# A change to a kernel

A Trainium2 kernel in Tile. Each change is traced through the code before it is run; then its result is given, and at the end why.

## The inputs

From the reference program:

~~~python
D_MODEL = 1024
BATCH = 1
SEQ = 1024
DEPTH = 2
CTX_LEN = 256
GRID_W = 64
N_MIXERS = 3
HEAD_DIM = 64
N_HEADS = D_MODEL // HEAD_DIM
N_KV_HEADS = max(1, N_HEADS // 4)
NA_WIN_H = 8
NA_WIN_W = 16
NA_QCOLS = 16
NA_KCOLS = NA_QCOLS + NA_WIN_W
SWA_RADIUS = 128
Q_BLOCK = 128
ROPE_THETA = 10000.0
D_FF = ((8 * D_MODEL // 3 + 127) // 128) * 128
CONV_W = 3
RMS_EPS = 1e-6
NEG_INF = -1e30
N_LAYERS_NA = (DEPTH + N_MIXERS - 1) // N_MIXERS
N_LAYERS_SWA = (DEPTH + N_MIXERS - 2) // N_MIXERS
N_LAYERS_GA = (DEPTH + N_MIXERS - 3) // N_MIXERS
kernel_name = 'hybrid_na_swa_axial_gqa_convffn_trunk'
_drawn_inputs = setup_inputs
def setup_inputs(seed: int = 0) -> dict:
    key = jax.random.key(seed)
    ks = iter(jax.random.split(key, 32))
    d = D_MODEL
    qkv_na = d + 2 * N_HEADS * HEAD_DIM
    qkv_gqa = d + 2 * N_KV_HEADS * HEAD_DIM
    def nrm(shape, scale):
        return scale * jax.random.normal(next(ks), shape, jnp.float32)
    return {
        'x': nrm((BATCH, SEQ, d), 1.0),
        'c': nrm((BATCH, d), 1.0),
        'ctx': nrm((BATCH, CTX_LEN, d), 1.0),
        'c_ctx': nrm((d,), 1.0),
        'w_mod': nrm((DEPTH, d, 6 * d), 0.5 * d ** -0.5),
        'b_mod': nrm((DEPTH, 6 * d), 0.02),
        'g_attn': 1.0 + nrm((DEPTH, d), 0.02),
        'g_ffn': 1.0 + nrm((DEPTH, d), 0.02),
        'na_w_qkv': nrm((N_LAYERS_NA, d, qkv_na), d ** -0.5),
        'na_g_q': 1.0 + nrm((N_LAYERS_NA, HEAD_DIM), 0.02),
        'na_g_k': 1.0 + nrm((N_LAYERS_NA, HEAD_DIM), 0.02),
        'na_rpb': nrm((N_LAYERS_NA, N_HEADS, 2 * NA_WIN_H - 1, 2 * NA_WIN_W - 1), 0.5),
        'na_w_o': nrm((N_LAYERS_NA, d, d), d ** -0.5),
        'swa_w_qkv': nrm((N_LAYERS_SWA, d, qkv_gqa), d ** -0.5),
        'swa_g_q': 1.0 + nrm((N_LAYERS_SWA, HEAD_DIM), 0.02),
        'swa_g_k': 1.0 + nrm((N_LAYERS_SWA, HEAD_DIM), 0.02),
        'swa_sink': nrm((N_LAYERS_SWA, N_HEADS), 0.5),
        'swa_w_o': nrm((N_LAYERS_SWA, d, d), d ** -0.5),
        'ga_w_qkv': nrm((N_LAYERS_GA, d, qkv_gqa), d ** -0.5),
        'ga_g_q': 1.0 + nrm((N_LAYERS_GA, HEAD_DIM), 0.02),
        'ga_g_k': 1.0 + nrm((N_LAYERS_GA, HEAD_DIM), 0.02),
        'ga_w_o': nrm((N_LAYERS_GA, d, d), d ** -0.5),
        'ffn_w_up': nrm((DEPTH, d, 2 * D_FF), d ** -0.5),
        'ffn_conv_w': nrm((DEPTH, CONV_W, 2 * D_FF), CONV_W ** -0.5),
        'ffn_conv_b': nrm((DEPTH, 2 * D_FF), 0.02),
        'ffn_w_down': nrm((DEPTH, D_FF, d), D_FF ** -0.5),
    }
def setup_inputs(seed=0):
    import zlib
    import numpy as np
    out = dict(_drawn_inputs(seed))
    spreads = {}
    factors = {'g_attn': 8.0,
     'g_ffn': 6.342,
     'na_g_q': 8.0,
     'na_g_k': 8.0,
     'na_rpb': 6.385,
     'swa_g_q': 8.0,
     'swa_g_k': 8.0,
     'swa_sink': 8.0,
     'ffn_conv_b': 6.86}
    for name, (base, spread) in spreads.items():
        noise = np.random.default_rng([zlib.crc32(name.encode()), seed]).standard_normal(out[name].shape)
        drawn = base * np.exp(spread * noise) if base else spread * noise
        out[name] = jnp.asarray(drawn.astype(out[name].dtype))
    for name, factor in factors.items():
        out[name] = (out[name] * factor).astype(out[name].dtype)
    return out
~~~

## The kernel

This version passes the check below. Parts that the changes do not touch are left out, as marked.

~~~python
import math
from contextlib import ExitStack
import numpy as np
import concourse.bass as bass
import concourse.tile as tile
from concourse import mybir
from concourse.masks import make_identity
from concourse._compat import with_exitstack
F32 = mybir.dt.float32
F32R = mybir.dt.float32r
AF = mybir.ActivationFunctionType
ALU = mybir.AluOpType
AX = mybir.AxisListType
P = 128
D = 1024
KT = 8
T = 1024
TC = 256
NTOK = T + TC
NT = NTOK // P
H = 16
HP = 8
DH = 64
FF = 2816
FT = FF // P
NKV = 4
# ... lines 27 to 31 left out
    def __init__(self):
        self.jobs = []
    def add(self, gen, rank=0):
        self.jobs.append((rank, gen))
        self.jobs.sort(key=lambda j: j[0])
    def tick(self, n=1):
        for _ in range(n):
# ... lines 39 to 49 left out
class InOrder:
    on = False
    def __init__(self, tc, eng):
        self.tc, self.eng, self.last = tc, eng, None
    def __getattr__(self, name):
        f = getattr(self.eng, name)
        def call(*a, **k):
            r = f(*a, **k)
            if InOrder.on and self.last is not None:
                self.tc.add_manual_dep(r.ins, self.last, mybir.DependencyInfo(
# ... lines 60 to 67 left out
    def __init__(self, caps):
        self.caps = caps
        self.ops = []
        self.writer, self.readers = {}, {}
        self.turns = {}
        self.held = []
    def op(self, eng, dur, fn, reads=(), writes=(), key=0.0, acq=(), rel=()):
        engs = [(eng, dur)] if isinstance(eng, str) else list(zip(eng, dur))
        i = len(self.ops)
        deps = set()
        for r in reads:
            if r in self.writer:
                deps.add(self.writer[r])
            self.readers.setdefault(r, []).append(i)
        for w in writes:
            if w in self.writer:
                deps.add(self.writer[w])
            deps.update(self.readers.get(w, ()))
            self.writer[w], self.readers[w] = i, []
        deps.discard(i)
        turn = []
        for c in {(tag, tok[0]) for tag, tok, _ in acq}:
            turn.append((c, self.turns.get(c, 0)))
            self.turns[c] = turn[-1][1] + 1
        self.ops.append(dict(engs=engs, fn=fn, key=(key, i), deps=deps, acq=acq, rel=rel, turn=turn, w=list(writes)))
# ... lines 93 to 108 left out
        for tag, tok, uses in self.held:
            live[tag].append([tok, uses, 0.0])
        order = []
# ... lines 112 to 138 left out
        done = 0
# ... lines 140 to 204 left out
def trunk_kernel(ctx, tc, xperm, xseq, cc, wmod, bmod, gnorm, na_wqkv, na_gq, na_gk, na_bias, na_wo,
# ... lines 206 to 208 left out
    act, dve, pool, pe, dma = [InOrder(tc, e) for e in (nc.scalar, nc.vector, nc.gpsimd, nc.tensor, nc.sync)]
    cpool = ctx.enter_context(tc.tile_pool(name="const", bufs=1))
    tiny = ctx.enter_context(tc.tile_pool(name="tiny", bufs=2))
    hpool = ctx.enter_context(tc.tile_pool(name="hpool", bufs=2))
    rpool = ctx.enter_context(tc.tile_pool(name="rpool", bufs=3))
    wring = ctx.enter_context(tc.tile_pool(name="wring", bufs=WBUFS))
# ... lines 215 to 220 stand in the diff
    dve.memset(cpad, 0.0)
    dma.dma_start(cpad[:, :, 0:2], cc)
    idf = cpool.tile([P, P], F32, name="idf")
    make_identity(nc, idf)
# ... lines 225 to 234 left out
    modc = cpool.tile([P, 2, 2, 6, 8], F32, name="modc")
# ... lines 236 to 239 left out
    W = Weave()
    def split(dst_hi, dst_lo, src):
        act.activation(dst_hi, src, AF.Copy)
        dve.tensor_tensor(out=dst_lo, in0=src, in1=dst_hi.bitcast(F32), op=ALU.subtract)
    def mod_finish(l, v, acc, alloc):
# ... lines 245 to 248 left out
        for r in range(2):
            src = tp[:, :256].rearrange("p (s g q) -> p g s q", s=2, g=4)[:, :, :, r]
            dst = modc[:, l, r, v, :].rearrange("p (g s) -> p g s", s=2)
# ... lines 252 to 263 left out
    def mod_job(l, v, kt, alloc, wait):
        raw = rpool.tile([P, 1024], F32, tag="raw", name=f"wm{l}{v}{kt}")
        dma.dma_start(raw, wmod[l, kt * P:(kt + 1) * P, v * D:(v + 1) * D])
        for _ in range(wait):
            yield
        acc = alloc()
# ... lines 270 to 280 left out
    def rsqrt_gen(v, n, tag, res, wait=0):
# ... lines 282 to 285 left out
        for _ in range(1 + wait):
# ... lines 287 to 290 left out
    class Norm:
        def __init__(self, x, n, lw, alloc, alloc2=None):
            self.x, self.n, self.lw, self.alloc, self.alloc2 = x, n, lw, alloc, alloc2 or alloc
            self.acc = None
            self.sq = None
            self.done = 0
        def square(self, kt):
            n = self.n
            if kt > 0:
                if kt == 1:
                    self.acc = self.alloc()
                k = kt - 1
                g = k % 4
                pe.matmul(self.acc[32 * g:32 * g + 32, :n], ones[:, :32], self.sq[:, :n],
                          start=(k < 4), stop=(k >= 4), skip_group_check=True)
            if kt < KT:
                self.sq = self.lw.tile([P, 512], F32, tag="sq", name="sq", bufs=2)
                act.activation(self.sq[:, :n], self.x[:, kt, :], AF.Square)
# ... lines 309 to 332 left out
        def apply(self, l, r, which, hi, lo, t0, n):
            sl = slice(t0, t0 + n)
            pend = None
            for kt in range(KT + 1):
# ... lines 337 to 344 left out
                if pend is not None:
                    k, t = pend
                    dve.scalar_tensor_tensor(out=lo[:, k, sl], in0=t[:, :n], scalar=modc[:, l, r, 3 * which, k:k + 1],
                                             in1=hi[:, k, sl].bitcast(F32), op0=ALU.add, op1=ALU.subtract)
                    self.done = k + 1
                pend = nxt
                yield
    def h_tiles(nm, n):
        t = [[hpool.tile([P, KT, 512], F32R, tag=f"h{s}", name=f"{nm}{c}{s}", bufs=2) for s in ("hi", "lo")]
             for c in range(2)]
        if n == 3:
# ... lines 356 to 361 stand in the diff
    def t_pe(n):
        return max(n, 256) / 2400.0
    def t_dve(n):
        return 0.065 + n / 960.0
    def t_act(n):
        return 0.094 + n / 1200.0
    def t_actp(n):
        return 0.051 + n / 1200.0
    def t_pool(n):
        return 0.15 + n / 480.0
# ... lines 372 to 376 left out
    class Slabs:
        def __init__(self, src, engs):
            self.src, self.engs, self.w, self.raw = src, engs, {}, {}
        def load(self, i):
            raw = rpool.tile([P, 1024], F32, tag="raw", name="slab")
            dma.dma_start(raw[:, :768], self.src[i // 4, i % 4])
            self.raw[i] = raw
        def hi(self, i):
            self.w[i] = [a[:, :768] for a in w_pair()]
            act.activation(self.w[i][0], self.raw[i][:, :768], AF.Copy)
        def lo(self, i, e):
            hi, lo = self.w[i]
            ENG[e].tensor_tensor(out=lo, in0=self.raw[i][:, :768], in1=hi.bitcast(F32), op=ALU.subtract)
        def get(self, i):
            return [a.rearrange("p (k c) -> p k c", k=2) for a in self.w[i]]
        def ahead(self, n):
            self.n_ahead = n
            for i in range(n):
                self.load(i)
            for i in range(n):
                self.hi(i)
                self.lo(i, "pool" if i < 2 else "dve")
# ... lines 399 to 404 left out
    def plan_qkv_mm(sc, key, psa, h, tt, slabs, s, J, c0=0, hkey=None):
        hh, hl = h[tt // 4]
        sl = slice((tt % 4) * P, (tt % 4) * P + P)
        for kt in range(KT):
            def mm(e, kt=kt):
                if kt == 0:
                    J["acc"] = psa("mm", F32)
                wh, wl = [a[:, kt % 2, c0:384] for a in slabs.get(4 * s + kt // 2)]
                for i, (a, w) in enumerate(((hh, wh), (hl, wh), (hh, wl))):
                    pe.matmul(J["acc"][:, c0:384], a[:, kt, sl], w, start=(kt == 0 and i == 0),
                              stop=(kt == KT - 1 and i == 2))
# ... lines 416 to 420 left out
        I = J["id"]
# ... lines 422 to 452 left out
    def plan_su(sc, key, I, units, groups, psa, wk, reads, write, n_add):
        J = {}
        K = lambda *a: I + a
# ... lines 456 to 476 left out
        uses = [sum(1 for g in groups if any(u == k for _, _, us in g for u, _ in us)) for k in range(2)]
# ... lines 478 to 522 left out
        for gi, g in enumerate(groups):
# ... lines 524 to 536 left out
            def hi(e, gi=gi, cols=cols):
                J["hi", gi] = wk.tile([P, 512], F32R, tag="pthi", name="pthi", bufs=PTB)
                act.activation(J["hi", gi][:, :cols], J["pt", gi][:, :cols], AF.Copy)
            sc.op("act", t_actp(cols), hi, reads=[K("pt", gi)], writes=[K("hi", gi)], key=key,
                  acq=[("pthi", K("hi", gi), 2)])
            def lo(e, gi=gi, cols=cols):
                J["lo", gi] = wk.tile([P, 512], F32R, tag="ptlo", name="ptlo", bufs=PTB)
                dve.tensor_tensor(out=J["lo", gi][:, :cols], in0=J["pt", gi][:, :cols],
                                  in1=J["hi", gi][:, :cols].bitcast(F32), op=ALU.subtract)
            sc.op("dve", t_dve(cols), lo, reads=[K("pt", gi), K("hi", gi)], writes=[K("lo", gi)], key=key,
                  acq=[("ptlo", K("lo", gi), 1)], rel=[K("pt", gi), K("hi", gi)])
            for part in ("hi", "lo"):
# ... lines 549 to 555 left out
                sc.op("pe", len(g) * t_pe(256), pvm, reads=[K(part, gi)] + [vk for _, vk, _ in g], writes=[K("pv")], key=key,
                      acq=[("pv", K("pv"), 1)] if first == 0 else (),
                      rel=[K(part, gi)] + ([vk for _, vk, _ in g] if part == "lo" else []))
                first += len(g)
        def up(e):
            J["up"] = wk.tile([DH, 256], F32, tag="pvup", name="pvup", bufs=2)
            act.activation(J["up"], J["pv"][DH:P, :256], AF.Copy)
        sc.op("act", t_actp(256), up, reads=[K("pv")], writes=[K("up")], key=key, acq=[("pvup", K("up"), 1)])
# ... lines 564 to 569 stand in the diff
            tc.tile_pool(name="lw0", bufs=2, reuse_waits="tile") as lw, \
            tc.tile_pool(name="ps0", bufs=1, space=PS) as ps:
        norms = []
        xs = {}
        for c in (2, 0, 1):
            t0, n = CH[c]
# ... lines 576 to 581 left out
        for kt in range(KT):
# ... lines 583 to 587 left out
        def stats(c):
            nm = Norm(xs[c], CH[c][1], lw, lambda: ps.tile([P, 512], F32, tag=f"n{c}", name="nps", bufs=1))
# ... lines 590 to 594 left out
        for c in (2, 0, 1):
            W.add(stats(c))
            W.drain()
        for kt in range(KT):
            for v in range(2):
                mod_mm(accs[v], kt, raws[kt][:, v, :], kt == 0, kt == KT - 1)
        for v in range(2):
            sb = tiny.tile([P, 256], F32, tag="modsb", name="modsb0", bufs=2)
            act.activation(sb, accs[v][:, :256], AF.Copy)
            W.add(mod_finish(0, v, sb, lambda: ps.tile([P, 512], F32, tag="modt", name="modt", bufs=2)))
        W.drain()
        for c, nm in norms:
            W.add(nm.apply(0, int(c == 2), 0, h[c][0], h[c][1], 0, CH[c][1]))
            W.drain()
    fin = ph.enter_context(tc.tile_pool(name="fin0", bufs=1, reuse_waits="tile"))
    wk = ph.enter_context(tc.tile_pool(name="wk0", bufs=2, reuse_waits="tile"))
    ps = ph.enter_context(tc.tile_pool(name="psa0", bufs=1, space=PS, reuse_waits="tile"))
# ... lines 612 to 614 left out
    psa = ps_alloc(ps)
    SBUFS, PTB = 5, 2
# ... lines 617 to 620 left out
    dma.dma_start(gq, na_gq)
    dma.dma_start(gk, na_gk)
    gg = fin.tile([P, DH], F32, name="gg")
    dve.scalar_tensor_tensor(out=gg, in0=gq, scalar=DH ** -0.5, in1=gk, op0=ALU.mult, op1=ALU.mult)
    kkl = fin.tile([P, 2, T], F32R, name="kkl")
    kll = fin.tile([P, T], F32R, name="kll")
    def pair(a):
# ... lines 628 to 633 stand in the diff
    AHEAD, TAILT = 4, 3
    QA = (("dve", "pool"), (0.47, 1.1))
    QB = ("pool", 1.27)
    def plan_na_qkv(n):
        hp, tt = n // NT, ORDER[n % NT]
        key = n + QKEY
        I = ("q0", hp, tt)
        J = dict(id=I)
        K = lambda *a: I + a
        cx = tt >= 8
# ... lines 644 to 646 left out
            J["raw"] = wk.tile([P, 384], F32, tag="qraw", name="qraw", bufs=2)
# ... lines 648 to 661 left out
            ENG[e].tensor_tensor(out=vt[:, :, DH:P], in0=pair(J["raw"][:, 256:384]), in1=vt[:, :, 0:DH].bitcast(F32),
                                 op=ALU.subtract)
# ... lines 664 to 731 left out
    def plan_na_su(n):
        hp, i = divmod(n, 10)
        su, e = (4, 0, 1, 2, 3)[i // 2], i % 2
        key = n + LEAD
        f = F[hp]
        I = ("su0", hp, su, e)
        b = {0: 0, 1: 1, 3: 2}.get(su)
        if b is not None:
            def load(eng):
                b0, b1 = BSEG[b]
                t = wk.tile([P, 640], F32, tag="bias", name="bias", bufs=3)
                dma.dma_start(t[:, :b1 - b0], na_bias[2 * hp + e, :, b0:b1])
                bias[hp, e, b] = t
# ... lines 745 to 747 left out
        reads = [("kkc", hp), ("klc", hp)] + [("q", hp, 2 * su + k) for k in range(2)]
        for k in range(2):
            tt = 2 * su + k
            ch = NA_SEES[tt] if tt < 8 else ()
            def get(tt=tt, ch=ch):
                q = f["q"][tt]
                u = dict(q=q[:, e, :], qh=q[r, e, :], kkc=f["kkc"][:, e, :], klc=f["klc"][r, :], sink=None)
                if tt < 8:
                    ks = slice(ch[0] * P, (ch[-1] + 1) * P)
# ... lines 757 to 767 left out
        if su < 4:
# ... lines 769 to 774 left out
            if k0 + 2 < 8:
                g.append(val(k0 + 2) + ([(1, col(k0 + 1, k0 + 2))],))
            groups.append(g)
        ok = ("osb", hp, su)
        def write(sc, J, K):
            def add(eng):
                if e == 0:
# ... lines 782 to 791 stand in the diff
        key = 9 + 2 * n
        st = {}
        def load(e):
            st["raw"] = rpool.tile([P, 1024], F32, tag="raw", name="wm")
            dma.dma_start(st["raw"], wmod[0, kt * P:(kt + 1) * P, v * D:(v + 1) * D])
        I = ("mod", v, kt)
        sc.op("dma", 1.8, load, writes=[I + ("raw",)], key=key - 4, acq=[("raw", I + ("raw",), 1)])
        def mm(e):
            st["acc"] = psa("pt", F32)
            mod_mm(st["acc"], kt, st["raw"], True, True)
        sc.op("pe", 0.503, mm, reads=[I + ("raw",)], writes=[I + ("acc",)], key=key, acq=[("pt", I + ("acc",), 1)],
              rel=[I + ("raw",)])
        def add(e):
            if kt == 0:
                mod_sum[0, v] = tiny.tile([P, 256], F32, tag="modsb", name="modsb", bufs=2)
                dve.tensor_copy(mod_sum[0, v], st["acc"][:, :256])
            else:
                dve.tensor_tensor(out=mod_sum[0, v], in0=mod_sum[0, v], in1=st["acc"][:, :256], op=ALU.add)
        sc.op("dve", t_dve(256), add, reads=[I + ("acc",)], writes=[("modsum", v)], key=key, rel=[I + ("acc",)])
        if kt == KT - 1:
# ... lines 812 to 818 left out
            sc.op("dve", 0.4, fin_, reads=[("modt", v)], writes=[("modc", v)], key=key, rel=[("modt", v)])
    for hp in range(HP):
        for j in range(4):
            slabs.plan(sc, 4 * hp + j, NT * hp + QKEY, NT)
        for k in range(NT):
            plan_na_qkv(NT * hp + k)
        for k in range(10):
# ... lines 826 to 835 stand in the diff
        lw = ph.enter_context(tc.tile_pool(name=f"lw{l + 1}", bufs=2, reuse_waits="tile"))
        ps = ph.enter_context(tc.tile_pool(name=f"psf{l}", bufs=2, space=PS, reuse_waits="tile"))
        def ps_u(nm):
            return ps.tile([P, 2, 512], F32, tag="u", name=nm, bufs=2)
        def ps_dn():
            return ps.tile([P, 512], F32, tag="dn", name="dn", bufs=2)
        def ps_uc():
            return ps.tile([P, 512], F32, tag="uc", name="uc", bufs=1)
# ... lines 844 to 850 stand in the diff
            if ft < FT:
                pos["a", ft] = len(srcs)
                srcs.append(w_up[l, ft])
            if ft > 0 and ft != FT - 1:
                pos["d", ft - 1] = len(srcs)
                srcs.append(w_down[l, ft - 1])
            if ft < FT:
                pos["g", ft] = len(srcs)
                srcs.append(w_up[l, ft + FT])
# ... lines 860 to 867 stand in the diff
                raw = rpool.tile([P, 1024], F32, tag="raw", name="wraw")
                dma.dma_start(raw, srcs[i])
                wst[i] = raw
                cnt["dma"] += 1
        def w_split(i):
            while cnt["split"] <= min(i, len(srcs) - 1):
                j = cnt["split"]
                w_dma(j + 1)
                a, b = w_pair()
                split(a, b, wst[j])
                wst[j] = (a, b)
# ... lines 879 to 915 stand in the diff
            if h2[c] is None:
                if c < 2:
                    h2[c] = [hpool.tile([P, KT, 512], F32R, tag=f"h{s}", name=f"h2{l}{s}", bufs=2) for s in ("hi", "lo")]
                else:
                    h2[c] = [hpool.tile([P, KT, 256], F32R, tag=f"hc{s}", name=f"h2c{s}", bufs=1) for s in ("hi", "lo")]
            nm.square(KT)
# ... lines 922 to 931 stand in the diff
                m = 0
                for kt in range(KT):
                    ks = slice(kt * P, (kt + 1) * P)
                    for w, o in ((whi, ot[c][0]), (whi, ot[c][1]), (wlo, ot[c][0])):
                        pe.matmul(acc[:, 0, :n], w[:, ks], o[:, kt, :], start=(m == 0), stop=(m == 23))
                        m += 1
                    if kt == 1 and dt > 0:
                        dve.scalar_tensor_tensor(out=X[c][:, dt - 1, :], in0=pacc[:, 0, :n],
                                                 scalar=modc[:, l, int(c == 2), 2, dt - 1:dt], in1=X[c][:, dt - 1, :],
# ... lines 941 to 946 stand in the diff
                        W.tick()
                pacc = acc
                i += 1
            dve.scalar_tensor_tensor(out=X[c][:, KT - 1, :], in0=pacc[:, 0, :n],
                                     scalar=modc[:, l, int(c == 2), 2, KT - 1:KT], in1=X[c][:, KT - 1, :],
                                     op0=ALU.mult, op1=ALU.add)
            nm.square(KT - 1)
# ... lines 954 to 956 left out
        def up_mm(st, part, c, k0):
            whi, wlo = wst[pos["ag"[part], st["ft"]]]
            acc = st["u", part][:, c, :] if c < 2 else st["uc"][:, part * 256:part * 256 + 256]
            for k in (k0, k0 + 1):
                assert nms[c].done > k
                ks = slice(k * P, (k + 1) * P)
# ... lines 963 to 965 left out
        def conv_gen(st, part, which):
            ft = st["ft"]
            w = cv[:, l, ft + part * FT, :]
            if ("U", part) not in st:
                st["U", part] = gp.tile([P, NTOK], F32, tag=f"u{part}", name=f"u{part}", bufs=1)
# ... lines 971 to 976 left out
            for tap, d in ((0, -1), (2, 1)):
                for acc, t0, n in segs:
                    for a in range(0, n, CONV_STEP):
                        lo, hi = max(a, -d), min(a + CONV_STEP, n - max(d, 0))
# ... lines 981 to 1007 left out
        def down_evac(acc, fts, dt, c):
            t0, n = chunks[c]
# ... lines 1010 to 1017 left out
        def down(fts, dt, c):
            t0, n = chunks[c]
            acc = ps_dn()
            ds = slice(dt * P, (dt + 1) * P)
            for ft in fts:
                assert (ft, c) in ready, (l, ft, c, ready)
                whi, wlo = wst[pos["d", ft]]
                hi, lo = G[ft]
# ... lines 1026 to 1030 left out
        def flush():
            while dq:
                down_evac(*dq.pop(0))
        todo = []
        mods = list(mods)
        mi = 0
        nticks = 0
        w_split(pos["g", 0])
# ... lines 1039 to 1045 stand in the diff
                order = [(0, 2), (1, 2), (0, 0), (0, 1), (1, 0), (1, 1)]
            half = len(order) // 2
            for oi, (part, c) in enumerate(order):
                if ("u", part) not in st:
                    st["u", part] = ps_u("u")
                if c == 2 and "uc" not in st:
                    st["uc"] = ps_uc()
                for k0 in range(0, KT, 2):
# ... lines 1054 to 1058 left out
                    if k0 == 2:
                        if oi == 0:
                            w_split(pos["g", ft])
                        elif oi == half:
                            w_split(pos["a", ft + 1] if ft + 1 < FT else pos["d", ft])
                    if k0 == 6 and oi == half - 1 and ft > 0:
                        pass
                    if mods and ft > 0 and nticks % 9 == 0:
# ... lines 1067 to 1073 stand in the diff
        e, f = FT - 2, FT - 1
        pend = [((e, f), 2), ((e, f), 0), ((e, f), 1)] if nch == 3 else [((e,), 0), ((f,), 0), ((e, f), 1)]
        while todo:
            down(*todo.pop(0))
            W.tick()
        w_split(pos["d", FT - 1])
        if tail:
            tail()
        for fts, c in pend:
            nm = after(X, c, lw, (ps_uc, ps_misc if c == 0 else lambda: ps_u("nps")[:, 0, :]), "norm") if fts[-1] == f and after else None
# ... lines 1084 to 1093 left out
        W.drain()
        return ph, X
    h = sums1 = None
    def after0(X, c, lw, alloc, what):
# ... lines 1098 to 1100 left out
        def gen(nm):
# ... lines 1102 to 1108 left out
                sums1 = rpool.tile([P, 1024], F32, tag="raw", name="sums1")
# ... lines 1110 to 1114 left out
            if c == 0:
                t0 = CH[c][0]
# ... lines 1117 to 1131 left out
    for k in range(2):
        dma.dma_start(rc[:, :, k, :], rope_c)
        dma.dma_start(rs[:, :, k, :], rope_s)
        pool.tensor_tensor(out=rc[:, :, k, :], in0=rc[:, :, k, :],
                           in1=gqk[:, k, :].unsqueeze(1).to_broadcast([P, 8, DH]), op=ALU.mult)
        for a, b in ((0, 32), (32, 0)):
# ... lines 1138 to 1144 stand in the diff
    wk = ph.enter_context(tc.tile_pool(name="wk1", bufs=2, reuse_waits="tile"))
    ps = ph.enter_context(tc.tile_pool(name="psa1", bufs=1, space=PS, reuse_waits="tile"))
    psa = ps_alloc(ps)
    kkl1 = fin.tile([P, T], F32R, name="kkl1")
# ... lines 1149 to 1154 stand in the diff
        K = lambda *a: ("n1",) + a
        key = -100
        for k in range(KT):
            sc.op("x", HREADY / KT, lambda e: None, writes=[("h1", 0, k)], key=key)
        def mp(e):
            B["mp"] = psa("pt", F32)
# ... lines 1161 to 1192 left out
            def load(e, j=j):
                B["x", j] = rpool.tile([P, 1024], F32, tag="raw", name="x1")
                dma.dma_start(B["x", j], x_dram[:, KT * n + 2 * j * n:KT * n + 2 * (j + 1) * n])
# ... lines 1196 to 1212 left out
    def plan_sw_qkv(n):
        g, tt = n // NT, ORDER[n % NT]
        key = n / NT * 16 + QKEY1
        odd = g % 2
        lat = tt < 8
        I = ("q1", g, tt)
        J = dict(id=I)
        K = lambda *a: I + a
# ... lines 1221 to 1224 left out
            J["raw"] = wk.tile([P, 384], F32, tag="qraw", name="qraw", bufs=2)
# ... lines 1226 to 1238 left out
            ENG[e].tensor_tensor(out=vt[:, DH:P], in0=J["raw"][:, 320:384], in1=vt[:, 0:DH].bitcast(F32), op=ALU.subtract)
# ... lines 1240 to 1299 left out
        def kev(e):
            if tt == ORDER[0]:
                f["kkc"] = fin.tile([P, TC], F32R, tag="kkc", name="kkc", bufs=2)
            dst = kkl1[:, tt * P:(tt + 1) * P] if lat else f["kkc"][:, (tt - 8) * P:(tt - 7) * P]
# ... lines 1304 to 1310 left out
        if lat:
            def trq(e):
                J["pt"] = psa("pt", F32R)
                for i in range(4):
                    pe.transpose(J["pt"][:, i * P:(i + 1) * P], J["st"][:, i, :], idr)
            sc.op("pe", 0.22, trq, reads=[K("qh"), K("ql")], writes=[K("pt")], key=key, acq=[("pt", K("pt"), 1)],
                  rel=[K("st")])
            def qev(e):
# ... lines 1319 to 1324 stand in the diff
        key = n + LEAD1
        f = F1[g]
        lo, hi = max(j - 1, 0), min(j + 1, 7)
        ks = slice(lo * P, (hi + 1) * P)
        odd = g % 2
        I = ("su1", g, j, pr)
        units = []
        for k in range(2):
# ... lines 1333 to 1338 left out
            units.append(dict(nl=(hi - lo + 1) * P, sink=1, get=get, mask_key=[], rel_c=[("q", g, j), ("kkc", g)],
                              rel_l=[("q", g, j)]))
        reads = [("q", g, j), ("kkc", g), ("kl", odd, 8)]
        reads += [("kk", t) for t in range(lo, hi + 1)] + [("kl", odd, t) for t in range(lo, hi + 1)]
        lst = [(8, 0), (9, P)] + [(b, TC + (b - lo) * P) for b in range(lo, hi + 1)]
        lst = [(lambda t=t: f["v"][t], ("v", g, t), [(0, c), (1, c)]) for t, c in lst]
        ok = ("osb", g, j // 4, pr)
# ... lines 1346 to 1360 stand in the diff
        sc.hold("w", ("w", i), NT)
    plan_norm1()
    for g in range(NKV):
        for j in range(4):
            if 4 * g + j >= slabs.n_ahead:
                slabs.plan(sc, 4 * g + j, 16 * g + QKEY1 if g else -200, NT)
        for k in range(NT):
# ... lines 1368 to 1377 stand in the diff
    r = np.arange(16)
    for kb in (0, 1, 2, 6, 7):
        qr, qc = np.repeat(r, 8), np.tile(np.arange(8), 16) + kb * 8
        kr = np.concatenate([np.repeat(r, 8) for _ in NA_SEES[kb]])
# ... lines 1382 to 1384 left out
        ok = (kr >= rs[:, None]) & (kr < rs[:, None] + 8) & (kc >= cs[:, None]) & (kc < cs[:, None] + 16)
# ... lines 1386 to 1397 left out
def _lay_x(x, ctx):
    parts = []
    for a in (x[:512], x[512:], ctx):
        parts.append(a.T.reshape(KT, P, -1).transpose(1, 0, 2).reshape(P, -1))
    return np.ascontiguousarray(np.concatenate(parts, axis=1))
# ... lines 1403 to 1405 left out
def layout(i):
    i = {k: np.asarray(v) for k, v in i.items()}
    x, cx = i["x"][0], i["ctx"][0]
# ... lines 1409 to 1448 left out
def build(arrays):
    import concourse.bacc as _bacc
    nc = _bacc.Bacc("TRN2", target_bir_lowering=False, num_devices=1, dynamic_dma_scratch_size=64)
    args = [nc.dram_tensor(f"in_{n}_dram", arrays[n].shape, mybir.dt.from_np(arrays[n].dtype), kind="ExternalInput").ap()
            for n in _INS]
    args.append(nc.dram_tensor("out_0_dram", (P, KT, T), F32, kind="ExternalOutput").ap())
# ... lines 1455 to 1464 left out
~~~

## The check

Each version is built for the chip and then run in the instruction-level simulator with its race detector on. The run must end, and the outputs must be finite and agree with the reference within bounds. A version can fail by a data race, a semaphore race, a deadlock, NaN or inf, wrong values, a read of memory that it has not written, or a refusal by the build. The simulator fills memory that was never written with NaN and refuses most reads of bytes that still belong to an earlier tile. Tile gives a tile its slot at its first write; tiles of one tag take their slots in the order in which the code first writes them, while other ready work may be reordered; a deadlock over slots is found when the kernel is built.

## Change 1, to the kernel above

~~~diff
--- before.py
+++ after.py
@@ -215,6 +215,7 @@
     dpool = ctx.enter_context(tc.tile_pool(name="dram", bufs=1, space=bass.MemoryType.DRAM))
     o_dram = [dpool.tile([HP, P, NTOK], F32, name="o_dram0"), dpool.tile([HP, P, T], F32, name="o_dram1")]
     x_dram = dpool.tile([P, KT * T], F32, name="x_dram")
+    c_dram = dpool.tile([P, KT * TC], F32, name="c_dram")
     def w_pair():
         return [wring.tile([P, 1024], F32R, tag=t, name=t) for t in ("whi", "wlo")]
     cpad = cpool.tile([P, KT, 32], F32, name="cpad")
@@ -356,6 +357,7 @@
             t.append([hpool.tile([P, KT, 256], F32R, tag=f"hc{s}", name=f"{nm}c{s}", bufs=1) for s in ("hi", "lo")])
         return t
     CH = [(0, 512), (512, 512), (1024, 256)]
+    WG0, WG1 = 5, 5
     CONV_STEP, CONV_YIELD = 1024, True
     ORDER = (8, 9, 0, 1, 2, 3, 4, 5, 6, 7)
     ENG = dict(pe=pe, act=act, dve=dve, pool=pool, dma=dma)
@@ -564,6 +566,64 @@
         write(sc, J, K)
     WL0 = (("dve", "pool"), (0.87, 1.75))
     WL1 = ("pool", 1.75)
+    class Pair:
+        def __init__(self, tiles):
+            self.tiles = tiles
+        def __getitem__(self, i):
+            p, k, t = i
+            return self.tiles[k // 4][p, k % 4, t]
+    class Oproj:
+        def __init__(self, sc, l, c, n, psa, gate, c_gate, w_gate):
+            self.sc, self.l, self.c, self.n, self.psa, self.gate, self.c_gate, self.w_gate = sc, l, c, n, psa, gate, c_gate, w_gate
+            self.ot, self.acc, self.w, self.raw = {}, {}, {}, {}
+        def o_tiles(self, c):
+            if c not in self.ot:
+                if c == 2:
+                    self.ot[2] = [hpool.tile([P, KT, 256], F32R, tag=f"hc{s}", name=f"oc{s}", bufs=1) for s in ("hi", "lo")]
+                else:
+                    for k in range(2):
+                        self.ot[k] = [hpool.tile([P, KT, 512], F32R, tag=f"h{s}", name=f"o{k}{s}", bufs=2)
+                                      for s in ("hi", "lo")]
+            return self.ot[c]
+        def split(self, c, name, n, src, dst, key, reads, rel):
+            sc = self.sc
+            def hi(e):
+                act.activation(dst(self.o_tiles(c)[0]), src(), AF.Copy)
+            def lo(e):
+                ENG[e].tensor_tensor(out=dst(self.ot[c][1]), in0=src(), in1=dst(self.ot[c][0]).bitcast(F32), op=ALU.subtract)
+            g = self.c_gate if c == 2 else self.gate
+            sc.op("act", t_act(n), hi, reads=reads + g, writes=[("oh",) + name], key=key, rel=rel)
+            sc.op(("pool", "dve"), (t_pool(n), t_dve(n)), lo, reads=reads + [("oh",) + name], writes=[("ol",) + name], key=key,
+                  rel=rel)
+        def weights(self, i, src, key, uses):
+            sc = self.sc
+            def load(e):
+                self.raw[i] = rpool.tile([P, 1024], F32, tag="raw", name="woraw")
+                dma.dma_start(self.raw[i], src)
+            def hi(e):
+                self.w[i] = w_pair()
+                act.activation(self.w[i][0], self.raw[i], AF.Copy)
+            def lo(e):
+                ENG[e].tensor_tensor(out=self.w[i][1], in0=self.raw[i], in1=self.w[i][0].bitcast(F32), op=ALU.subtract)
+            r = ("woraw", i)
+            sc.op("dma", 1.8, load, reads=self.w_gate, writes=[r], key=key, acq=[("raw", r, 2)])
+            sc.op("act", t_act(1024), hi, reads=[r], writes=[("woh", i)], key=key, acq=[("w", ("wo", i), uses)], rel=[r])
+            sc.op(("pool", "dve"), (2.28, 1.13), lo, reads=[r, ("woh", i)], writes=[("wol", i)], key=key, rel=[r])
+        def project(self, dt, key, parts, evac):
+            sc, n = self.sc, self.n
+            I = ("oa", dt)
+            for kt in range(KT):
+                def mm(e, kt=kt):
+                    if kt == 0:
+                        self.acc[dt] = self.psa("mm", F32)
+                    ks = slice(kt * P, (kt + 1) * P)
+                    hi, lo = self.ot[self.c]
+                    for i, (w, o) in enumerate(((0, hi), (0, lo), (1, hi))):
+                        pe.matmul(self.acc[dt][:, :n], self.w[dt][w][:, ks], o[:, kt, :], start=(kt == 0 and i == 0),
+                                  stop=(kt == KT - 1 and i == 2))
+                sc.op("pe", 3 * t_pe(n), mm, reads=[("woh", dt), ("wol", dt)] + parts[kt] + self.gate, writes=[I], key=key,
+                      acq=[("mm", I, 1)] if kt == 0 else (), rel=[("wo", dt)])
+            evac(dt, I)
     ph = ExitStack()
     slabs = Slabs(na_wqkv, WL0)
     with tc.tile_pool(name="x0", bufs=1, reuse_waits="tile") as xp, \
@@ -628,6 +688,9 @@
         return a.rearrange("p (e d) -> p e d", d=DH)
     F = {}
     sc = Sched(CAPS)
+    op0 = Oproj(sc, 0, 2, TC, psa, [("q0", HP - 1, tt, "acc") for tt in range(NT)],
+                [("q0", HP - 1, tt, "acc") for tt in (8, 9)], [("q0", HP - 1, WG0, "acc")])
+    OKEY = 1000
     LEAD, QKEY = 6.0, 0.0
     LEAD1, QKEY1 = 7.0, 0.0
     HREADY, NREADY = 10.0, 2.0
@@ -782,10 +845,20 @@
                     f["o", su] = wk.tile([P, 256], F32, tag="osb", name="osb", bufs=2)
                 dve.tensor_tensor(out=f["o", su][e * DH:(e + 1) * DH], in0=J["pv"][0:DH, :256], in1=J["up"], op=ALU.add)
             sc.op("dve", t_dve(256), add, reads=[K("up"), K("pv")], writes=[ok], key=key,
-                  acq=[("osb", ok, 1)] if e == 0 else (), rel=[K("pv"), K("up")])
-            if e == 1:
+                  acq=[("osb", ok, 1 if hp < HP - 1 else 2 if su == 4 else 4)] if e == 0 else (), rel=[K("pv"), K("up")])
+            if e == 0:
+                return
+            if hp < HP - 1:
                 sc.op("dma", 0.6, lambda eng: dma.dma_start(o_dram[0][hp, :, su * 256:(su + 1) * 256], f["o", su]),
-                      reads=[ok], key=key, rel=[ok])
+                      reads=[ok], writes=[("od", hp, su)], key=key, rel=[ok])
+            elif su == 4:
+                op0.split(2, (2, hp), 256, lambda: f["o", su], lambda a: a[:, hp, :], key, [ok], [ok])
+            else:
+                for c in range(2):
+                    op0.split(c, (c, hp, su), 128,
+                              lambda c=c: f["o", su].rearrange("p (k r c) -> p r k c", k=2, r=16)[:, 8 * c:8 * c + 8],
+                              lambda a: a[:, hp, :].rearrange("p (r k c) -> p r k c", r=8, k=8)[:, :, 2 * su:2 * su + 2],
+                              key, [ok], [ok])
         plan_su(sc, key, I, units, groups, psa, wk, reads, write, 1)
     def plan_mod(n):
         v, kt = 2 + n // 8, n % 8
@@ -826,10 +899,51 @@
             plan_na_su(10 * hp + k)
     for n in range(32):
         plan_mod(n)
+    def plan_oproj0():
+        C = {}
+        for j, (a, b) in enumerate(((0, 4), (4, 7))):
+            def load(e, j=j, a=a, b=b):
+                C[j] = rpool.tile([P, 4, TC], F32, tag="raw", name="craw")
+                dma.dma_start(C[j][:, :b - a], o_dram[0][a:b, :, T:].rearrange("k p t -> p k t"))
+            sc.op("dma", 1.8, load, reads=[("od", k, 4) for k in range(a, b)] + op0.gate, writes=[("craw", j)], key=OKEY + j,
+                  acq=[("raw", ("craw", j), 2)])
+            op0.split(2, (2, "j", j), 256 * (b - a), lambda j=j, n=b - a: C[j][:, :n], lambda x, a=a, b=b: x[:, a:b, :],
+                      OKEY + j, [("craw", j)], [("craw", j)])
+        parts = [[(x, 2, "j", int(k > 3)) for x in ("oh", "ol")] for k in range(7)] + [[(x, 2, 7) for x in ("oh", "ol")]]
+        xin = {}
+        def evac(dt, I):
+            def load(e):
+                xin[dt] = wk.tile([P, 384], F32, tag="qraw", name="cx", bufs=2)
+                dma.dma_start(xin[dt][:, :TC], xseq[:, KT * T + dt * TC:KT * T + (dt + 1) * TC])
+            xk = ("cx", dt)
+            sc.op("dma", 0.6, load, reads=[("q0", HP - 1, ORDER[-1], "raw")], writes=[xk], key=OKEY + dt, acq=[("qraw", xk, 1)])
+            def add(e):
+                dve.scalar_tensor_tensor(out=xin[dt][:, :TC], in0=op0.acc[dt][:, :TC], scalar=modc[:, 0, 1, 2, dt:dt + 1],
+                                         in1=xin[dt][:, :TC], op0=ALU.mult, op1=ALU.add)
+            sc.op("dve", t_dve(TC), add, reads=[I, ("modc", 2), xk], writes=[xk], key=OKEY + dt, rel=[I])
+            sc.op("dma", 0.6, lambda e: dma.dma_start(c_dram[:, dt * TC:(dt + 1) * TC], xin[dt][:, :TC]), reads=[xk],
+                  writes=[("cd", dt)], key=OKEY + dt, rel=[xk])
+        for dt in range(KT + 1):
+            op0.weights(dt, na_wo[dt % KT], OKEY + dt, KT)
+            if dt < KT:
+                op0.project(dt, OKEY + dt, parts, evac)
+        R = {}
+        for kt in range(HP - 1):
+            def load(e, kt=kt):
+                R[kt] = rpool.tile([P, T], F32, tag="raw", name="oraw")
+                dma.dma_start(R[kt], o_dram[0][kt, :, :T])
+            r = ("oraw", kt)
+            sc.op("dma", 1.8, load, reads=[("od", kt, su) for su in range(4)] + op0.gate, writes=[r], key=OKEY + 0.5 + kt,
+                  acq=[("raw", r, 4)])
+            for c in range(2):
+                op0.split(c, (c, kt), 512, lambda c=c, kt=kt: R[kt].rearrange("p (k r c) -> p r k c", k=8, r=16)[:, 8 * c:8 * c + 8],
+                          lambda a, kt=kt: a[:, kt, :].rearrange("p (r k c) -> p r k c", r=8, k=8), OKEY + 0.5 + kt, [r], [r])
+    plan_oproj0()
     print('L0 model', sc.run())
     ph.close()
-    def proj_ffn(l, chunks, last, mods, after, tail=None):
+    def proj_ffn(l, chunks, last, mods, after, tail, opj, done_x):
         nch = len(chunks)
+        ot, done = opj.ot, opj.c
         ph = ExitStack()
         gp = ph.enter_context(tc.tile_pool(name=f"gp{l}", bufs=2, reuse_waits="tile"))
         xpool = ph.enter_context(tc.tile_pool(name=f"xf{l}", bufs=1, reuse_waits="tile"))
@@ -844,7 +958,7 @@
         def ps_misc():
             return ps.tile([P, 512], F32, tag="misc", name="misc", bufs=1)
         wo = (na_wo, sw_wo)[l]
-        srcs = [wo[dt] for _ in range(nch) for dt in range(KT)]
+        srcs = [wo[dt] for _ in range(nch - 1) for dt in range(KT)]
         n_wo = len(srcs)
         pos = {}
         for ft in range(FT + 1):
@@ -860,8 +974,8 @@
             if ft == FT - 1:
                 pos["d", ft - 1] = len(srcs)
                 srcs.append(w_down[l, ft - 1])
-        wst = {}
-        cnt = dict(dma=0, split=0)
+        wst = {0: opj.w[KT]}
+        cnt = dict(dma=1, split=1)
         def w_dma(upto):
             while cnt["dma"] < min(upto, len(srcs)):
                 i = cnt["dma"]
@@ -879,37 +993,22 @@
                 cnt["split"] += 1
             w_dma(i + 3)
         X = []
+        w_dma(2)
         for c, (t0, n) in enumerate(chunks):
+            if c in done_x:
+                X.append(done_x[c])
+                continue
             x = xpool.tile([P, KT, n], F32, name=f"x{l}_{c}")
             X.append(x)
-        ot = h_tiles(f"o{l}", nch)
-        def x_load(c):
+        todo_x = [(c, k) for c in range(min(nch, 2)) if c not in done_x for k in range(0, KT, 2)]
+        def x_load(c, k):
             t0, n = chunks[c]
-            dma.dma_start(X[c], (xseq, x_dram)[l][:, KT * t0:KT * (t0 + n)].rearrange("p (k t) -> p k t", k=KT))
-        def o_load(kt):
-            raw = rpool.tile([P, T], F32, tag="raw", name="oraw")
-            dma.dma_start(raw, o_dram[l][kt, :, :T])
-            for c in range(2):
-                hi, lo = ot[c][0][:, kt, :], ot[c][1][:, kt, :]
-                if l == 0:
-                    src = raw.rearrange("p (k r c) -> p r k c", k=8, r=16)[:, 8 * c:8 * c + 8]
-                    hi, lo = [a.rearrange("p (r k c) -> p r k c", r=8, k=8) for a in (hi, lo)]
-                else:
-                    src = raw[:, 512 * c:512 * (c + 1)]
-                split(hi, lo, src)
-        w_dma(1)
-        for kt in range(KT):
-            o_load(kt)
-            if kt == 1:
-                x_load(0)
-                w_split(0)
-        x_load(1)
-        if nch == 3:
-            x_load(2)
-            for k in range(0, KT, 4):
-                raw = rpool.tile([P, 4, TC], F32, tag="raw", name="oraw")
-                dma.dma_start(raw, o_dram[l][k:k + 4, :, T:].rearrange("k p t -> p k t"))
-                split(ot[2][0][:, k:k + 4, :], ot[2][1][:, k:k + 4, :], raw)
+            src = c_dram if c == 2 else (xseq, x_dram)[l][:, KT * t0:KT * (t0 + n)]
+            dma.dma_start(X[c][:, k:k + 2, :], src[:, k * n:(k + 2) * n].rearrange("p (k t) -> p k t", k=2))
+        x_load(*todo_x.pop(0))
+        for k in range(0, KT, 2):
+            if nch == 3:
+                x_load(2, k)
         h2 = [None] * 3
         nms = {}
         def finish_norm(nm, c):
@@ -922,10 +1021,22 @@
             yield
             yield from nm.rstd()
             yield from nm.apply(l, int(c == 2), 1, h2[c][0], h2[c][1], 0, chunks[c][1])
+        def norm_done(c):
+            nm = nms[c]
+            for k in range(0, KT, 2):
+                nm.square(k)
+                nm.square(k + 1)
+                yield
+            yield from finish_norm(nm, c)
+        for c in range(nch):
+            nms[c] = Norm(X[c], chunks[c][1], lw, ps_uc, ps_misc)
+        W.add(norm_done(done))
         i = 0
         for c in range(nch):
+            if c == done:
+                continue
             n = chunks[c][1]
-            nm = nms[c] = Norm(X[c], n, lw, ps_uc, ps_misc)
+            nm = nms[c]
             for dt in range(KT):
                 whi, wlo = wst[i]
                 acc = ps_u("oacc")
@@ -941,6 +1052,8 @@
                                                  op0=ALU.mult, op1=ALU.add)
                     if kt == 2:
                         w_split(i + 1)
+                        if todo_x:
+                            x_load(*todo_x.pop(0))
                     if kt == 4 and dt > 0:
                         nm.square(dt - 1)
                     if kt % 2:
@@ -1039,7 +1152,7 @@
         for ft in range(FT):
             st = dict(ft=ft)
             if ft == 0:
-                order = [(p, c) for c in range(nch) for p in range(2)]
+                order = [(p, c) for c in ((0, 2, 1) if nch == 3 else (0, 1)) for p in range(2)]
             else:
                 order = [(p, c) for p in range(2) for c in range(nch)]
             if ft == FT - 1 and nch == 3:
@@ -1067,7 +1180,7 @@
                         W.add(mod_job(*mods.pop(0), ps_misc, 8))
                 if ft == FT - 1 and c > 0:
                     W.add(conv_gen(st, part, (c - 1,)))
-                elif ft < FT - 1 and c == nch - 1:
+                elif ft < FT - 1 and all(p != part for p, _ in order[oi + 1:]):
                     W.add(conv_gen(st, part, range(nch - 1)))
                 if oi == half - 1 and ft > 0 and ft < FT - 1:
                     todo += [((ft - 1,), dt, c2) for dt in range(KT) for c2 in range(nch)]
@@ -1138,7 +1251,7 @@
             pool.tensor_tensor(out=rs[:, :, k, a:a + 32], in0=rs[:, :, k, a:a + 32],
                                in1=gqk[:, k, b:b + 32].unsqueeze(1).to_broadcast([P, 8, 32]), op=ALU.mult)
     slabs = Slabs(sw_wqkv, WL1)
-    ph, X = proj_ffn(0, CH, False, [(1, v, kt) for v in range(6) for kt in range(KT)], after0, lambda: slabs.ahead(AHEAD))
+    ph, X = proj_ffn(0, CH, False, [(1, v, kt) for v in range(6) for kt in range(KT)], after0, lambda: slabs.ahead(AHEAD), op0, {})
     ph.close()
     ph = ExitStack()
     fin = ph.enter_context(tc.tile_pool(name="fin1", bufs=1, reuse_waits="tile"))
@@ -1149,6 +1262,8 @@
     kl2 = fin.tile([P, NTOK], F32R, name="kl2")
     F1 = {}
     sc = Sched(CAPS)
+    op1 = Oproj(sc, 1, 0, 512, psa, [("q1", NKV - 1, tt, "acc") for tt in range(NT)], [],
+                [("q1", NKV - 1, WG1, "acc")])
     def plan_norm1():
         B = dict()
         nt, n = 4, 512
@@ -1319,6 +1434,7 @@
                 q = f["q"][tt] = fin.tile([P, 4, P], F32R, tag="q", name="q", bufs=8)
                 copy(e, q.rearrange("p a b -> p (a b)"), J["pt"].bitcast(F32))
             sc.op("act", t_actp(512), qev, reads=[K("pt")], writes=[qk], key=key, acq=[("q", qk, 8)], rel=[K("pt")])
+    O = {}
     def plan_sw_su(n):
         g, i = divmod(n, 16)
         j, pr = i // 2, i % 2
@@ -1346,15 +1462,20 @@
         def write(sc, J, K):
             def add(e):
                 if j % 4 == 0:
-                    f["o", pr] = wk.tile([P, 512], F32, tag="osb", name="osb", bufs=2)
+                    f["o", pr] = O[j // 4, pr] = wk.tile([P, 512], F32, tag="osb", name="osb", bufs=2)
                 for k in range(2):
                     dve.tensor_tensor(out=f["o", pr][k * DH:(k + 1) * DH, (j % 4) * P:(j % 4 + 1) * P],
                                       in0=J["pv"][0:DH, k * P:(k + 1) * P], in1=J["up"][:, k * P:(k + 1) * P], op=ALU.add)
             sc.op("dve", 2 * t_dve(128), add, reads=[K("up"), K("pv")], writes=[ok], key=key,
-                  acq=[("osb", ok, 1)] if j % 4 == 0 else (), rel=[K("pv"), K("up")])
-            if j % 4 == 3:
-                sc.op("dma", 0.6, lambda e: dma.dma_start(o_dram[1][2 * g + pr, :, (j - 3) * P:(j + 1) * P], f["o", pr]),
-                      reads=[ok], key=key, rel=[ok])
+                  acq=[("osb", ok, 1 if g < NKV - 1 else 2)] if j % 4 == 0 else (), rel=[K("pv"), K("up")])
+            if j % 4 < 3:
+                return
+            kt = 2 * g + pr
+            if g < NKV - 1:
+                sc.op("dma", 0.6, lambda e: dma.dma_start(o_dram[1][kt, :, (j - 3) * P:(j + 1) * P], f["o", pr]),
+                      reads=[ok], writes=[("od", kt, j // 4)], key=key, rel=[ok])
+            else:
+                op1.split(j // 4, (j // 4, kt), 512, lambda: O[j // 4, pr], lambda a: a[:, kt, :], key, [ok], [ok])
         plan_su(sc, key, I, units, [lst[i:i + 2] for i in range(0, len(lst), 2)], psa, wk, reads, write, 2)
     sc.hold("raw", "sums1", 1)
     for i in range(slabs.n_ahead):
@@ -1368,10 +1489,41 @@
             plan_sw_qkv(NT * g + k)
         for k in range(16):
             plan_sw_su(16 * g + k)
+    def plan_oproj1():
+        xt = [None, None]
+        for k in range(2):
+            def load(e, k=k):
+                xt[k] = hpool.tile([P, 4, 512], F32, tag=("hchi", "hclo")[k], name=f"x1_{k}", bufs=1)
+                dma.dma_start(xt[k].rearrange("p k t -> p (k t)"), x_dram[:, 2048 * k:2048 * (k + 1)])
+            sc.op("dma", 3.2, load, reads=op1.gate, writes=[("xc", k)], key=OKEY + k)
+        def evac(dt, I):
+            def add(e):
+                x = xt[dt // 4][:, dt % 4, :]
+                dve.scalar_tensor_tensor(out=x, in0=op1.acc[dt], scalar=modc[:, 1, 0, 2, dt:dt + 1], in1=x,
+                                         op0=ALU.mult, op1=ALU.add)
+            sc.op("dve", t_dve(512), add, reads=[I, ("xc", dt // 4)], writes=[("x", dt)], key=OKEY + dt, rel=[I])
+        R = {}
+        for kt in range(6):
+            def load(e, kt=kt):
+                R[kt] = rpool.tile([P, T], F32, tag="raw", name="oraw")
+                dma.dma_start(R[kt], o_dram[1][kt])
+            r = ("oraw", kt)
+            sc.op("dma", 1.8, load, reads=[("od", kt, k) for k in range(2)] + op1.gate, writes=[r], key=OKEY - 6 + kt,
+                  acq=[("raw", r, 4)])
+            for c in range(2):
+                op1.split(c, (c, kt), 512, lambda c=c, kt=kt: R[kt][:, 512 * c:512 * (c + 1)], lambda a, kt=kt: a[:, kt, :],
+                          OKEY - 6 + kt + 100 * c, [r], [r])
+        parts = [[(x, 0, kt) for x in ("oh", "ol")] for kt in range(KT)]
+        for dt in range(KT + 1):
+            op1.weights(dt, sw_wo[dt % KT], OKEY + dt, KT)
+            if dt < KT:
+                op1.project(dt, OKEY + dt, parts, evac)
+        return xt
+    xt1 = plan_oproj1()
     print("L1 model", sc.run())
     ph.close()
     c1.close()
-    ph, X = proj_ffn(1, CH[:2], True, [], None)
+    ph, X = proj_ffn(1, CH[:2], True, [], None, None, op1, {0: Pair(xt1)})
     ph.close()
 def _na_bias_index():
     tabs = []
~~~

### Trace

1. Hunks in order.
 - `c_dram` is a new DRAM tile, and `WG0, WG1 = 5, 5` is new.
 - `Pair` and `Oproj` touch hpool tags `hhi/hlo/hchi/hclo`, `raw`, `whi/wlo` and PSUM `mm`.
 - `op0` is created. The last head pair's `osb` is split straight into `ot` instead of going to DRAM.
 - `plan_oproj0` does the context projection inside the scheduler.
 - `proj_ffn` has one chunk fewer of `wo`, `wst[0]` preloaded, x loads in pieces, `norm_done`, ft=0 order (0,2,1) and a new conv condition.
 - Layer 1: `op1`, dict `O`, and `plan_oproj1`, with x chunk 0 in `hchi/hclo`.

2. Release counts.
 - `osb` for hp=7, su=4 has uses 2, and one `split` gives `rel` twice. For su<4 there are 4 uses, and two splits give two each.
 - Layer 1 has 2 uses and one split.
 - `craw` has 2 uses for one split, `oraw` has 4 for two.
 - `("wo", dt)` has 8 uses for eight `mm` ops. dt=8 has none, so it stays live for `wst = {0: opj.w[KT]}`.
 - `qraw` for `cx` has 1 use, released by the store. All agree.

3. Names. `parts` reads `("oh",2,"j",0)` for k 0..3, `("oh",2,"j",1)` for k 4..6 and `("oh",2,7)`. The writers are `("oh",)+(2,"j",j)` and `("oh",)+(2,hp)` with hp=7, so each exists. In layer 1, `(0,kt)` comes from R for kt 0..5 and from g=3 for `2*g+pr` = 6, 7. The gate names `(...,"acc")` rest on a writer in lines left out.

4. Are all parts of `ot[0]`, `ot[1]` written before the FFN phase reads them? `range(HP-1)` covers kt 0..6. kt=7 is written by su 0..3, each with 8 rows, columns `2*su:2*su+2` and 8 wide. The source is 256 = 2·16·8, sliced to [P,8,2,8]; the destination is [P,8,2,8]. Four su cover k=0..7, for both c. The four writes complete the row.

5. Slots of `hhi/hlo` (2 each). Layer-0 `h[0]`, `h[1]` hold both until their last qkv matmuls. `self.gate` lists all ten `acc` of the last hp, so `o0/o1` are written after those reads in code order. `oc` waits only for tt 8, 9, the readers of the context tile. `h2c` is emitted by `norm_done`, after every read of `oc`. In layer 1, `x1_k` is [P,4,512] F32 = 8192 B per partition, and [P,8,256] is also 8192 B. Its load reads the gate, and nch=2 never asks for another `hc` tile. Slots hold.

6. `Pair(xt1)`: the list is filled during `sc.run()` and `Pair` is built afterwards, so `tiles[k // 4]` is a tile. The printed uses in `square` and in the `dt` loop are `self.x[:, kt, :]` and `X[c][:, dt - 1, :]`, both three indices with an integer in the middle. `down_evac` is left out.

7. Late binding of `O[j//4, pr]`: could a g=2 write replace the g=3 entry? The `osb` acquisitions share class `("osb","osb")` and take turns in plan order, so g=2 is emitted first. The tile for j=4 has another key. The question is answered by the `turn` list.

8. Context values: `xseq[:, KT*T + dt*TC ...]` matches `_lay_x`, where the context part starts at 8·1024. `modc[:, 0, 1, 2, dt]` is the context row, gate v=2. `("modc", 2)` is written by `fin_` in `plan_mod`, planned earlier. The add takes one PSUM input and one SBUF input on VectorE, which is legal. `c_dram` columns `dt*256` are written for all eight dt and read as `src[:, k*n:(k+2)*n]` with n=256.

9. Operands of the new split: `ENG[e]` can be pool, but `src()` and both destinations are SBUF. The Trainium skill's PSUM page bars GpSimd from PSUM only, so this is allowed.

10. Weight order in `proj_ffn`: `srcs` has 16 `wo` entries (8 in layer 1). `i` starts at 0 and skips `done`. `wst[0]` is `na_wo[8 % 8]` = `wo[0]`. `w_dma(2)` loads index 1; at dt=0, kt=2, `w_split(1)` splits it, then `w_dma(4)`. Index `i` reaches 16 exactly at `pos["a",0]`.

11. X loads in layer 0. `todo_x` has 8 entries, the first issued at once. dt=0,1,2 at kt=2 load k=2,4,6 of chunk 0. The update of plane dt-1 comes at kt=1 of dt: dt=1 reads plane 0, dt=3 reads plane 2 (loaded at dt=0), dt=7 reads plane 6 (loaded at dt=2). Chunk 1 loads at dt=3..6, before its loop. All of X[2] is loaded before `norm_done`.

12. PSUM tag `uc` has bufs=1: can the norm of `done` still hold it when the next norm asks? `norm_done` emits squares on ticks 1 to 4 and `square(KT)` on tick 5. Ticks come at odd kt, four per dt. The next norm allocates in `square(1)` at dt=2, kt=4, after 10 ticks. That leaves ticks 6 to 10 for `rstd` to read the sum. Formerly `finish_norm` began at tick 1, so the margin shrinks by four. The body of `rstd` is left out. `sq` (bufs 2) is free by tick 5, before `square(0)` after tick 6.

13. New order at ft=0: (0,0),(1,0),(0,2),(1,2),(0,1),(1,1). `uc` is now asked for after eight k0 steps, while the norm of chunk 1 finishes. Tick counts per step are in lines left out. The chunk-1 matmuls come after sixteen steps, with `assert nms[c].done > k`. For conv, `all(p != part ...)` is true at (0,1) and (1,1), the last of each part, so both chunks and context are finished. Part 1 in `uc` starts after part 0's group ended, so no open group loses its bits.

14. Scheduler jam: `woraw` may hold raw slots while waiting for `w`, and `craw` needs raw before any project runs. `w_gate` opens at tt=5, when all slabs of the last group are in. When the slabs are released, the waiting woraw move to `w`; `craw` keys 1000 and 1001 precede later weights. CAPS, WBUFS and the picking rule are left out. No certain cycle appears.

15. Another jam: `osb` (2 slots) is held by su=0 and 1 until all qkv of hp=7. The gate needs only qkv work, whose printed tags (`qraw`, `mm`, `pt`) are not freed by the `osb` add. Nothing printed closes a cycle.

16. Weighing. No printed line shows a missing write, a wrong index or a wrong count. The riskiest new access is the shared single `uc` bank between `norm_done` and the next norm; the ten ticks counted before `square(1)` leave it room, and failure there would be a deadlock found by the build. The forecast is that it passes, with deadlock as the main alternative.

Verdict before the run: it passes the check (chance of passing: 77 in 100).

### Result

The version passed the check.

## Why change 1 passed

A near version read memory that it had not written, or went out of bounds:

~~~text
RuntimeError: Attempt to read data for sbuf tensor x0_2_11066 (id: 2060) accessed memory that's potentially conflicting with
  - S_10592 (line 487, id: 1991)
~~~

From that version to this one:

~~~diff
--- before.py
+++ after.py
@@ -1001,15 +1001,13 @@
             x = xpool.tile([P, KT, n], F32, name=f"x{l}_{c}")
             X.append(x)
-        def x_loads():
-            for c, (t0, n) in sorted(enumerate(chunks), key=lambda i: i[0] == 2):
-                if c not in done_x:
-                    src = c_dram if c == 2 else (xseq, x_dram)[l][:, KT * t0:KT * (t0 + n)]
-                    for k in range(0, KT, 2):
-                        dma.dma_start(X[c][:, k:k + 2, :], src[:, k * n:(k + 2) * n].rearrange("p (k t) -> p k t", k=2))
-                        yield
-            while True:
-                yield
-        xl = x_loads()
-        next(xl)
+        todo_x = [(c, k) for c in range(min(nch, 2)) if c not in done_x for k in range(0, KT, 2)]
+        def x_load(c, k):
+            t0, n = chunks[c]
+            src = c_dram if c == 2 else (xseq, x_dram)[l][:, KT * t0:KT * (t0 + n)]
+            dma.dma_start(X[c][:, k:k + 2, :], src[:, k * n:(k + 2) * n].rearrange("p (k t) -> p k t", k=2))
+        x_load(*todo_x.pop(0))
+        for k in range(0, KT, 2):
+            if nch == 3:
+                x_load(2, k)
         h2 = [None] * 3
         nms = {}
@@ -1055,5 +1053,6 @@
                     if kt == 2:
                         w_split(i + 1)
-                        next(xl)
+                        if todo_x:
+                            x_load(*todo_x.pop(0))
                     if kt == 4 and dt > 0:
                         nm.square(dt - 1)
@@ -1182,5 +1181,5 @@
                 if ft == FT - 1 and c > 0:
                     W.add(conv_gen(st, part, (c - 1,)))
-                elif ft < FT - 1 and c == nch - 1:
+                elif ft < FT - 1 and all(p != part for p, _ in order[oi + 1:]):
                     W.add(conv_gen(st, part, range(nch - 1)))
                 if oi == half - 1 and ft > 0 and ft < FT - 1:
~~~

The easiest break is the early norm of the context chunk. `W.add(norm_done(done))` runs before the projection loop, and its first resumed step does `nm.square(0)` and `nm.square(1)` on `X[2]`. In code order the writes must come first. The loop `for k in range(0, KT, 2)` with `x_load(2, k)` issues all four pieces before that line.

The near version puts chunk 2 last through `key=lambda i: i[0] == 2`. One `next(xl)` runs up front and one per `dt` at `kt == 2`. The first piece of `X[2]` is item 9, so it comes at `dt` = 7, while ticks begin at `dt` = 0, `kt` = 1. The message names a read of `x0_2` that meets bytes of an `S` tile. In the printed code order the first reader of `X[2]` is the Square activation in `nm.square(0)`. The rule, taken from the check's statement and the message, is that a tile must be written before it is read; most reads of bytes that still belong to an earlier tile are refused.

The near version also kept `c == nch - 1`. With the ft=0 order (0, 2, 1), that adds `conv_gen(st, part, range(nch - 1))` after (0,2) and after (1,2), before the chunk 1 matmuls of that part. `all(p != part for p, _ in order[oi + 1:])` waits for (0,1) and (1,1). No run shows this second fault alone.

On a chip. No chip run of this version is shown, and a pass in the simulator leaves that open.

The trace in hindsight. The forecast was right. Step 11 decided it: all of `X[2]` is loaded before `norm_done`, and the seven remaining pieces fall at `dt` 0 to 6, which recounts correctly. Step 13 closed the conv condition. The final step ranked the `uc` bank first instead of the early read of `X[2]`. Its ten ticks before `square(1)` recount as 4 + 4 + 2. Steps 3, 6, 12, 13, 14 and 15 leaned in part on left-out lines: the `acc` writers, `down_evac`, `rstd`, the tick counts, and CAPS with the picking rule. The pass settles the slot and jam doubts of steps 12 to 15 for the build and simulator only.

To carry over. When a norm or convolution is queued as a generator ahead of a reordered loop, find the tick at which it first reads each chunk, and check that every piece of that chunk is loaded or computed earlier in code order.
